# A change to a kernel

A Trainium2 kernel in Tile. Each change is traced through the code before it is run; then its result is given, and at the end why.

## The inputs

From the reference program:

~~~python
D_MODEL = 1024
BATCH = 1
SEQ = 2048
DEPTH = 1
DEC_BATCH = 8
DEC_SEQ = 16
PAST_LEN = 2048
CHUNK = 64
MIX_WIDTH = D_MODEL
M_WIDTH = MIX_WIDTH // 2
S_WIDTH = MIX_WIDTH - M_WIDTH
M_HEADS = 4
M_DK = M_WIDTH // M_HEADS
M_DV = M_DK
S_GROUPS = 4
CONV_W = 3
D_FF = 4 * D_MODEL
N_MOD = 6
EPS = 1e-6
OFF_Q = 0
OFF_K = OFF_Q + M_WIDTH
OFF_V = OFF_K + M_WIDTH
OFF_O = OFF_V + M_WIDTH
OFF_I = OFF_O + M_WIDTH
OFF_F = OFF_I + M_HEADS
OFF_B = OFF_F + M_HEADS
OFF_C = OFF_B + S_WIDTH
OFF_X = OFF_C + S_WIDTH
N_IN = OFF_X + S_WIDTH
kernel_name = "hybrid_mlstm_shortconv_streaming_step"
_drawn_inputs = setup_inputs
def setup_inputs(seed: int = 0) -> dict:
    key = jax.random.key(seed)
    ks = jax.random.split(key, 20)
    d = D_MODEL
    def nrm(k, shape, s):
        return s * jax.random.normal(k, shape, jnp.float32)
    b_in = nrm(ks[12], (DEPTH, N_IN), 0.02).at[:, OFF_F:OFF_B].add(jnp.linspace(3.0, 6.0, M_HEADS))
    return {
        "x_prompt": nrm(ks[0], (BATCH, SEQ, d), 1.0),
        "x_sample": nrm(ks[1], (DEC_BATCH, DEC_SEQ, d), 1.0),
        "c_prompt": nrm(ks[2], (BATCH, d), 1.0),
        "c_sample": nrm(ks[3], (DEC_BATCH, d), 1.0),
        "state_C": nrm(ks[4], (DEPTH, DEC_BATCH, M_HEADS, M_DK, M_DV), 0.1),
        "state_n": nrm(ks[5], (DEPTH, DEC_BATCH, M_HEADS, M_DK), 0.1),
        "state_m": nrm(ks[6], (DEPTH, DEC_BATCH, M_HEADS), 0.5),
        "state_conv": nrm(ks[7], (DEPTH, DEC_BATCH, CONV_W - 1, S_WIDTH), 1.0),
        "w_ada": nrm(ks[8], (DEPTH, d, N_MOD * d), 0.5 * d ** -0.5),
        "b_ada": nrm(ks[9], (DEPTH, N_MOD * d), 0.02),
        "g_norm1": 1.0 + nrm(ks[10], (DEPTH, d), 0.02),
        "w_in": nrm(ks[11], (DEPTH, d, N_IN), d ** -0.5),
        "b_in": b_in,
        "conv_w": nrm(ks[13], (DEPTH, CONV_W, S_WIDTH), CONV_W ** -0.5),
        "g_mix_out": 1.0 + nrm(ks[14], (DEPTH, MIX_WIDTH), 0.02),
        "w_out": nrm(ks[15], (DEPTH, MIX_WIDTH, d), MIX_WIDTH ** -0.5),
        "g_norm2": 1.0 + nrm(ks[16], (DEPTH, d), 0.02),
        "w_up": nrm(ks[17], (DEPTH, d, D_FF), d ** -0.5),
        "w_down": nrm(ks[18], (DEPTH, D_FF, d), D_FF ** -0.5),
        "g_final": 1.0 + nrm(ks[19], (d,), 0.02),
    }
def setup_inputs(seed=0):
    import zlib
    import numpy as np
    out = dict(_drawn_inputs(seed))
    spreads = {}
    factors = {'g_mix_out': 21.699, 'g_norm2': 6.222, 'g_final': 7.906}
    for name, (base, spread) in spreads.items():
        noise = np.random.default_rng([zlib.crc32(name.encode()), seed]).standard_normal(out[name].shape)
        drawn = base * np.exp(spread * noise) if base else spread * noise
        out[name] = __import__('jax').numpy.asarray(drawn.astype(out[name].dtype))
    for name, factor in factors.items():
        out[name] = (out[name] * factor).astype(out[name].dtype)
    return out
~~~

## The kernel

This version passes the check below. Parts that the changes do not touch are left out, as marked.

~~~python
from contextlib import ExitStack, nullcontext
import numpy as np
import concourse.bass as bass
import concourse.tile as tile
from concourse import mybir
from concourse._compat import with_exitstack
F32 = mybir.dt.float32
F32R = mybir.dt.float32r
AF = mybir.ActivationFunctionType
ALU = mybir.AluOpType
ADD, SUB, MUL, MAX, MIN = ALU.add, ALU.subtract, ALU.mult, ALU.max, ALU.min
D = 1024
KT = 8
H = 4
NB = 8
TS = 16
EPS = 1e-6
NTOK = 2048
BLOCKS = [(0, 384, False), (384, 256, True), (640, 384, False), (1024, 384, False),
          (1408, 384, False), (1792, 384, False)]
HALVES = [(0, 364), (364, 364), (728, 364), (1092, 364), (1456, 360), (1816, 360)]
HN = 364
# ... lines 23 to 27 left out
QUAD = ((0, 0), (0, 1), (1, 1), (1, 0))
# ... lines 29 to 37 left out
def tile_hybrid(ctx: ExitStack, tc: tile.TileContext, xT, cst, early, rows_in, vgb, wada,
                wq, wk, wo, wvg, wbcx, wout, wup, wdown, cn_in, conv_in,
# ... lines 40 to 44 left out
    dram = ctx.enter_context(tc.tile_pool(name="dram", bufs=1, space=DRAM))
    acc5 = const.tile([128, 384], F32, name="acc5")
    pA = ctx.enter_context(ExitStack())
    wraw = pA.enter_context(tc.tile_pool(name="wraw", bufs=4))
    wsp = pA.enter_context(tc.tile_pool(name="wsp", bufs=3))
    nrm = pA.enter_context(tc.tile_pool(name="nrm", bufs=1))
    psm = pA.enter_context(tc.tile_pool(name="psm", bufs=NAT, space=PSUM))
# ... lines 52 to 60 left out
    W = {}
    def wload(key, src, shape, eng):
        n = int(np.prod(shape))
        raw = wraw.tile([128, 1040], F32, name="wraw", tag="wraw")
        nc.sync.dma_start(raw[:, :n], src)
        hi = wsp.tile([128, 1040], F32R, name="whi", tag="whi")
        lo = wsp.tile([128, 1040], F32R, name="wlo", tag="wlo")
        act.activation(hi[:, :n], raw[:, :n], AF.Copy)
        ins = eng.tensor_tensor(lo[:, :n], raw[:, :n], hi[:, :n].bitcast(F32), SUB).ins
        W[key] = tuple(z[:, :n].rearrange("p (a b) -> p a b", a=shape[0]) for z in (hi, lo))
        return ins
    sched = []
    def load(key, src, shape, eng=dve):
        sched.append(("load", (key, src, shape, eng)))
    def run(fn, *args):
        sched.append(("run", (fn, args)))
    def emit(ahead):
        loads = [e[1] for e in sched if e[0] == "load"]
        done = 0
        def fetch(upto):
            nonlocal done
            while done < min(upto, len(loads)):
                key, src, shape, eng = loads[done]
                if shape is None:
                    ada_load(*src)
                elif done < 3:
                    wload(key, src, shape, eng)
                else:
                    with tc.high_priority():
                        wload(key, src, shape, eng)
# ... lines 91 to 100 left out
    def mm3(out, lh, rh, first, last):
        pe.matmul(out, lh[0], rh[0], start=first, stop=False)
        pe.matmul(out, lh[0], rh[1], start=False, stop=False)
        pe.matmul(out, lh[1], rh[0], start=False, stop=last)
    def newton(out, v, y0, t, z=None, first=True):
        if first:
            dve.tensor_tensor(t, y0, y0, MUL)
        dve.scalar_tensor_tensor(t, t, -0.5, v, MUL, MUL)
        dve.scalar_tensor_tensor(out, t, 1.5, y0 if z is None else z, ADD, MUL)
    epst = const.tile([128, 1], F32, name="epst")
    dve.memset(epst, EPS)
    def rstd_parts(ps, n, scale):
        v = nrm.tile([128, 384], F32, name="rv", tag="rv")[:, :n]
        y0 = nrm.tile([128, 384], F32, name="ry", tag="ry")[:, :n]
        t = nrm.tile([128, 384], F32, name="rt", tag="rt")[:, :n]
        act.activation(y0, ps, AF.Ln, scale=scale, bias=epst)
        dve.tensor_scalar(v, ps, scale, EPS, MUL, ADD)
        act.activation(y0, y0, AF.Exp, scale=-0.5)
        act.activation(t, y0, AF.Square)
        return v, y0, t
    def sq_split(sq, n):
        hi = nrm.tile([128, 384], F32R, name="sqhi", tag="rt")[:, :n]
        lo = nrm.tile([128, 384], F32R, name="sqlo", tag="rv")[:, :n]
        act.activation(hi, sq, AF.Copy)
        dve.tensor_tensor(lo, sq, hi.bitcast(F32), SUB)
        return hi, lo
    def colsum(hl, n):
        ps = psm.tile([128, 512], F32, name="rms", tag="at")[:, :n]
        pe.matmul(ps, onesr, hl[0], start=True, stop=False)
        pe.matmul(ps, onesr, hl[1], start=False, stop=True)
        return ps
    def sq_add(acc, xk, first, n, eng=pool):
        if first:
            act.activation(acc, xk, AF.Square)
        else:
            sq = nrm.tile([128, 384], F32, name="sq", tag="sq", bufs=2)[:, :n]
            act.activation(sq, xk, AF.Square)
            eng.tensor_tensor(acc, acc, sq, ADD)
    def sumsq(xt, n, eng=pool, keep=False):
        acc = acc5[:, :n] if keep else nrm.tile([128, 384], F32, name="sacc", tag="sacc")[:, :n]
        for k in range(KT):
            sq_add(acc, xt[:, k, :n], k == 0, n, eng)
        return acc
    def rms_from(acc, n, out, split=False):
# ... lines 145 to 149 left out
        v, y0, t = rstd_parts(ps, n, 1.0 / D)
        newton(out, v, y0, t, first=False)
    def rtile(n):
        return nrm.tile([128, 384], F32, name="rbca", tag="rbca")[:, :n]
    def modulate(xt, r, c0, c1, npr, vA, vB, hi, lo, on_act=False):
        n = c1 - c0
        np_ = min(c1, npr) - c0
        for k in range(KT):
# ... lines 158 to 161 left out
            elif np_ > 0:
# ... lines 163 to 167 left out
            act.activation(hi[:, k, c0:c1], t, AF.Copy)
            dve.tensor_tensor(lo[:, k, c0:c1], t, hi[:, k, c0:c1].bitcast(F32), SUB)
# ... lines 170 to 179 left out
    pa = pA.enter_context(tc.tile_pool(name="pa", bufs=1))
    ctx.enter_context(tc.manual_schedule(engines={mybir.EngineType.PE}))
    x1s = [dram.tile([128, KT * n], F32, name=f"x1s{i}") for i, (_, n, _) in enumerate(BLOCKS)]
    x1r = [dram.tile([128, n], F32, name=f"x1r{i}") for i, (_, n, _) in enumerate(BLOCKS)]
    def seg(t0, n):
        return slice(KT * t0, KT * (t0 + n))
    def load_x(i):
        t0, n, _ = BLOCKS[i]
# ... lines 188 to 210 left out
    def ada_load(grp, s, raw=None):
        if raw is None:
            raw = pa.tile([128, 1032], F32, name="araw", tag=("araw", "cs0", "cs1")[s % 3])[:, :1024]
        nc.sync.dma_start(raw, wada[grp * 16 + s])
        W["ada", grp, s] = raw
    def ada_step(grp, s):
# ... lines 217 to 219 left out
        raw = W["ada", grp, s]
        for j in range(4):
            pe.matmul(adaps[half][32 * j:32 * j + 32], scs[:, k, :], raw[:, j * 256:j * 256 + 256],
                      start=(k == 0), stop=(k == KT - 1), tile_position=(0, 32 * j))
    def ada_end(grp, half):
# ... lines 225 to 233 left out
        for v2 in range(2):
            v = grp * 2 + v2
            src = pt[:, :, 64 * v2:64 * v2 + 64].rearrange("p b (j x) -> p j b x", j=2)[:, :, :, 0:9]
            dve.tensor_tensor(modT[:, v, ks].rearrange("p (j b) r -> p j b r", j=2), src,
# ... lines 238 to 263 left out
    def mod1(i, cuts):
        t0, n, smp = BLOCKS[i]
        npr = n - 128 if smp else n
        hi = pa.tile([128, KT, 384], F32R, name="hhi", tag="hhi")
        lo = pa.tile([128, KT, 384], F32R, name="hlo", tag="hlo")
        hcur[i] = (hi, lo)
        for c0, c1 in zip(cuts, cuts[1:]):
            modulate(xs[i], hcur["r", i], c0, c1, npr, 1, 0, hi, lo, i == 2)
    def mmtile(n):
        return psm.tile([128, 512], F32, name="mm", tag="mm", bufs=NMM)[:, :n]
    def proj(h, key, n, ps=None, k0=0, k1=KT, order=tuple(range(KT))):
        w = W[key]
# ... lines 276 to 281 left out
    def plan_block(i):
# ... lines 283 to 299 left out
        def begin_s():
            if smp:
                Z["cs"] = {}
                css = [pa.tile([128, 1032], F32, name="cs", tag=nm) for nm in ("araw", "cs0", "cs1")]
                css.append(xfull[i][:, 2048:3080])
                for hh in range(H):
                    cs = css[hh].rearrange("p (b e) -> p b e", b=NB)
                    with tc.issue_after(state["mark"]):
# ... lines 308 to 313 left out
        def vg(half, t, kks=(0, 1), tag="mm"):
# ... lines 315 to 318 left out
            sl = slice(t * 128, t * 128 + 128)
            for kk in kks:
                w = W["vg", i, half, kk]
                for k in range(4 * kk, 4 * kk + 4):
                    mm3(ps[:, :260], (h[0][:, k, sl], h[1][:, k, sl]), (w[0][:, k % 4], w[1][:, k % 4]),
# ... lines 324 to 331 left out
        def gates1():
# ... lines 333 to 339 left out
            dve.scalar_tensor_tensor(Z["lf"], fg, 0.0, e1, MIN, SUB)
        def gates2():
# ... lines 342 to 357 left out
            if smp:
                for b in range(NB):
                    sl = slice(npr + TS * b, npr + TS * b + TS)
                    dve.tensor_tensor_scan(M[:, sl], LF[:, sl], LI[:, sl], sm[:, b:b + 1], ADD, MAX)
# ... lines 362 to 366 left out
            dve.tensor_tensor(A, LI, Bc, SUB)
            dve.tensor_tensor(NM, Bc, M[:, :n], SUB)
            for c in range(npr // 128):
                sl = slice(c * 128, c * 128 + 128)
                mp = mprev if c == 0 else M[:, c * 128 - 1:c * 128]
                dve.tensor_scalar(NG[:, sl], NM[:, sl], mp, None, ADD)
# ... lines 373 to 386 left out
        def gates3():
            pt = psm.tile([128, 3, 3, 4], F32, name="pt", tag="at")
            for t in range(nt):
                sl = slice(t * 128, t * 128 + 128)
                pe.transpose(pt[:, t, 0, :], Z["A"][:, sl], ident[:4, :4])
                pe.transpose(pt[:, t, 1, :], Z["M"][:, sl], ident[:4, :4])
# ... lines 393 to 403 left out
        def qproj(hh):
            ps = proj(Z["h"], ("q", i, hh), n)
            Z["am"] = act.activation(Z["qT"][:, hh, :n], ps, AF.Identity, bias=bch[:, 0, hh:hh + 1]).ins
# ... lines 407 to 413 left out
        def hd_pre(c):
            if c:
                with tc.issue_after(Z["mark"]):
                    return hd_pre_(c)
            hd_pre_(c)
        def hd_pre_(c):
            sl = slice(c * 128, c * 128 + 128)
            smpc = c * 128 >= npr
            bc = pa.tile([128, 2, H, 128], F32, name="bc", tag="bc", bufs=2)
            for w in range(2):
                src = Z["scr"][:, w, sl]
                nc.gpsimd.dma_start(bc[:, w], src.unsqueeze(0).to_broadcast([128, 4, 128]))
# ... lines 426 to 428 left out
            Z["hd", c] = dict(X=X, gb=bc[:, 1], sl=sl, smpc=smpc)
            if c:
                hd_exp(c)
        def hd_exp(c):
            X, gb = Z["hd", c]["X"], Z["hd", c]["gb"]
            with tc.issue_after(Z["am"]):
# ... lines 435 to 437 left out
        def hd_s(c):
            Y = Z["hd", c]
            sl, kT, qT = Y["sl"], Z["kT"], Z["qT"]
            Y["qg"] = pa.tile([128, H, 128], F32, name="qg", tag="qg")
            Z["mark"] = state["mark"] = pool.tensor_tensor(Y["qg"], qT[:, :, sl], Y["gb"], MUL).ins
            pkt = psm.tile([128, H, 128], F32, name="pkt", tag="at")
            for hh in range(H):
                pe.transpose(pkt[:, hh], kT[:, hh, sl], ident)
            pS = psm.tile([128, H, 128], F32, name="pS", tag="at")
            for hh in range(H):
                pe.matmul(pS[:, hh], kT[:, hh, sl], qT[:, hh, sl], start=True, stop=True)
# ... lines 449 to 454 left out
            if Y["smpc"]:
                Y["km"] = []
                for e in range(2):
                    km = (kT, qT)[e][:, :, 256:384]
                    pool.tensor_tensor(km, kw, bmask[:, e:e + 1].unsqueeze(2).to_broadcast([128, H, 128]), MUL)
                    Y["km"].append(km)
# ... lines 461 to 470 left out
        def hd_num_(c, heads):
            Y = Z["hd", c]
            smpc, qg, sW = Y["smpc"], Y["qg"], Y["sW"]
            for hh in heads:
                pr, j = hh // 2, hh % 2
                if j == 0:
                    Y["pn"].append(psm.tile([128, 2, 129], F32, name="pn", tag="at"))
# ... lines 478 to 484 left out
                if smpc:
                    for e in range(2):
                        for p in range(4):
                            sl = slice(32 * p, 32 * p + 32)
                            pe.matmul(pn[sl, j], qz[:, e, sl], Z["cs"][hh][:, 2 * p + e],
# ... lines 490 to 494 left out
                hp = slice(2 * pr, 2 * pr + 2)
                den, ssq, hn = Y["den"], Y["ssq"], Y["hn"]
                dve.tensor_tensor(den[:, hp], pn[:, :, 128], Z["cols"][:, c, 1, hp], MAX)
                dve.scalar_tensor_tensor(den[:, hp], pn[:, :, 128], -1.0, den[:, hp], MUL, MAX)
                act.activation(hn[:, hp], pn[:, :, 0:128], AF.Copy)
                for h2 in (2 * pr, 2 * pr + 1):
                    act.activation(sW[:, h2], hn[:, h2], AF.Square, accum_out=ssq[:, h2:h2 + 1])
        def hd_norm_(c):
            Y = Z["hd", c]
# ... lines 504 to 517 left out
        def hd_upd(c, heads, q=0):
            Y = Z["hd", c]
            kw, gb = Y["kw"], Y["gb"]
            if Y["smpc"]:
                hh, cs = heads[0], Z["cs"][heads[0]]
                for b0 in (4 * q, 4 * q + 2):
                    pu = psm.tile([128, 2, 129], F32, name="pu", tag="at")
                    sl = slice(16 * b0, 16 * b0 + 32)
                    for j in range(2):
                        pe.matmul(pu[:, j], Y["km"][j][sl, hh], Z["vext"][sl, c, hh], start=True, stop=True,
# ... lines 528 to 546 left out
        def hd_out(c):
            Y = Z["hd", c]
            sl = Y["sl"]
# ... lines 550 to 553 left out
            dve.tensor_tensor(val, ph, Z["sig"][:, :, sl], MUL)
            act.activation(Z["mhi"][:, 0:4, sl], val, AF.Copy)
            pool.tensor_tensor(Z["mlo"][:, 0:4, sl], val, Z["mhi"][:, 0:4, sl].bitcast(F32), SUB)
        def cx(g):
            ps = proj(Z["h"], ("x", i, g), n)
            Z["xv"] = pa.tile([128, 384], F32, name="xv", tag="xv")[:, :n]
            Z["am"] = act.activation(Z["xv"], ps, AF.Identity, bias=bch[:, 5, g:g + 1]).ins
        def cc(g):
# ... lines 562 to 571 left out
            if smp:
                us = pa.tile([128, NB, TS + 2], F32, name="us", tag="us")
                dve.tensor_copy(us[:, :, 0:2], Z["cvs"][:, g])
                dve.scalar_tensor_tensor(us[:, :, 2:TS + 2], ps[:, npr:n].rearrange("p (b s) -> p b s", b=NB),
                                         bch[:, 4, g:g + 1],
                                         xv[:, npr:n].rearrange("p (b s) -> p b s", b=NB), ADD, MUL)
                nc.sync.dma_start(sconv_o[:, g], us[:, :, TS:TS + 2])
                ys = yc[:, npr:n].rearrange("p (b s) -> p b s", b=NB)
                dve.tensor_scalar(ys, us[:, :, 0:TS], convw[:, g, 0:1], None, MUL)
                for j in (1, 2):
                    dve.scalar_tensor_tensor(ys, us[:, :, j:j + TS], convw[:, g, j:j + 1], ys, MUL, ADD)
# ... lines 583 to 585 left out
        def cb_(g):
# ... lines 587 to 589 left out
            sq = nrm.tile([128, 384], F32, name="csq", tag="sq", bufs=2)[:, :n]
            act.activation(sq, yb, AF.Square)
            Z["yb"], Z["csq"] = yb, sq_split(sq, n)
# ... lines 593 to 598 left out
        def cend_(g):
            yb = Z["yb"]
            p2 = colsum(Z["csq"], n)
            v, y0, t = rstd_parts(p2, n, 1.0 / 128)
            dve.scalar_tensor_tensor(yb, yb, gmix[:, 4 + g:5 + g], y0, MUL, MUL)
            newton(yb, v, y0, t, yb, first=False)
            ia = act.activation(Z["mhi"][:, 4 + g, :n], yb, AF.Copy)
            iv = (dve if g == 3 else pool).tensor_tensor(Z["mlo"][:, 4 + g, :n], yb, Z["mhi"][:, 4 + g, :n].bitcast(F32), SUB)
            Z["last"] = (ia.ins, iv.ins)
        def mod1_after():
            with tc.issue_after(Z["last"][0]), tc.issue_after(Z["last"][1]):
                mod1(i + 1, [0, BLOCKS[i + 1][1]])
        def stats1_after():
            with tc.issue_after(Z["am"]):
# ... lines 613 to 624 left out
        def at(pos, fn, *a):
            sides.setdefault(pos, []).append((fn, a))
# ... lines 627 to 652 left out
        late = []
# ... lines 654 to 663 left out
        else:
# ... lines 665 to 674 left out
            for hh in range(4):
                for q in range(2):
                    if hh < 2:
                        at(s0 + 10 + 2 * hh + q, hd_upd, 1, [hh], q)
                    else:
                        late.append((hd_upd, 1, [hh], q))
# ... lines 681 to 690 left out
        if i == 0:
            run(warm)
            order = [0, 8, 1, 9, 2, 10, 11, 3, 12, 13, 14, 15, None, 4, 5]
            for s in order:
                if s is None:
                    run(first_mod, 1)
                elif s < 8:
                    run(vg, s % 2, s // 2, (0,), "at" if s % 2 else "mm")
                else:
                    run(ada_step, 0, s)
            load(("vg", 0, 1, 1), wvg[3], (4, 260))
            for half in range(2):
                for t in range(nt):
                    unit(vg, half, t, (1,))
        else:
            for half in range(2):
                for kk in range(2):
                    load(("vg", i, half, kk), wvg[half * 2 + kk], (4, 260))
                for t in range(nt):
                    unit(vg, half, t)
        for ch in "k0 q0 k1 q1 o0 k2 q2 k3 q3 o1 o2 o3".split():
            wt, fn = dict(k=(wk, kproj), q=(wq, qproj), o=(wo, oproj))[ch[0]]
            load((ch[0], i, int(ch[1])), wt[int(ch[1])], (KT, 128))
            unit(fn, int(ch[1]))
        for g in range(4):
            for nm, off, fn in (("x", 2, cx), ("c", 1, cc), ("b", 0, cb)):
                load((nm, i, g), wbcx[3 * g + off], (KT, 128), pool if nm == "c" else dve)
                unit(fn, g)
        load(("w", i, 0), wout[0], (KT, 128))
        run(outp, 0, 0, 7)
        run(cend, 3)
        load(("w", i, 1), wout[1], (KT, 128))
        run(outp, 1, 0, 7)
        load(("w", i, 2), wout[2], (KT, 128))
        run(outp, 2, 0, 2)
        run(outp, 0, 7, 8)
        run(outp, 1, 7, 8)
        run(outp, 2, 2, 8)
        if not last:
            run(mod1_after)
        for c in range(3, KT):
            load(("w", i, c), wout[c], (KT, 128), pool if c % 3 == 2 else dve)
            run(outp, c, 0, 8)
            if late:
                run(*late.pop(0))
        run(fin)
    def stats2_end(i):
        t0, n, _ = BLOCKS[i]
        r = rtile(n)
        rms_from(hcur["acc2", i], n, r)
        nc.sync.dma_start(x1r[i], r)
# ... lines 742 to 754 stand in the diff
        act.activation(y0, ps, AF.Ln, scale=1.0 / D, bias=epst)
        dve.tensor_scalar(v, ps, 1.0 / D, EPS, MUL, ADD)
        act.activation(y0, y0, AF.Exp, scale=-0.5)
        act.activation(t, y0, AF.Square)
        newton(r, v, y0, t, first=False)
    B = {}
    NP = len(HALVES) // 2
    us = [[dram.tile([128, 4, 7 * HALVES[2 * p][1]], F32, name=f"us{p}_{g}") for g in range(4)] for p in range(NP)]
    wsu = [dram.tile([128, 4, 512], F32, name=f"wsu{j}") for j in range(16)]
    wsd = [dram.tile([128, 4, 2048], F32, name=f"wsd{g}") for g in range(4)]
    def pieces(t0, n):
        for i, (b0, bn, _) in enumerate(BLOCKS):
            lo, hi = max(t0, b0), min(t0 + n, b0 + bn)
            if lo < hi:
                yield i, lo - b0, hi - lo, lo - t0
    def segments(t0, n):
        cuts = sorted({t0, t0 + n, *(c for c in (SPLIT, SPLIT + NB * TS) if t0 < c < t0 + n)})
        return [(a - t0, b - t0, SPLIT <= a < SPLIT + NB * TS) for a, b in zip(cuts, cuts[1:])]
    def split_w(key, src, n, bufs):
        hi = B["wl"].tile([128, n], F32R, name="whi", tag="whi", bufs=bufs)
        lo = B["wl"].tile([128, n], F32R, name="wlo", tag="wlo", bufs=bufs)
        act.activation(hi, src, AF.Copy)
        dve.tensor_tensor(lo, src, hi.bitcast(F32), SUB)
        W[key] = tuple(z.rearrange("p (a b) -> p a b", b=128) for z in (hi, lo))
    ORDER = (1, 6, 5, 7, 2, 3, 4)
    PLACE = {1: 0, 2: 1, 4: 2}
    SUMS = {5: 0, 6: 1, 7: 2, 3: 3}
    def wtile():
        return B["wr"].tile([128, 512], F32, name="wraw", tag="wraw", bufs=10)
    def fetch_w(p, j):
        raw = W["raw", p, j] = {}
        names = (("a", 0), ("a", 3), ("a", 2), ("a", 1)) if p == 0 else [("s", i) for i in ORDER]
        for kind, i in names:
            raw[kind, i] = wtile()
            if kind == "a":
                src = wup[j][:, i * 512:i * 512 + 512]
            elif i in PLACE:
                src = wup[j][:, PLACE[i] * 512:PLACE[i] * 512 + 512]
            else:
                src = wsu[j][:, SUMS[i]]
            nc.sync.dma_start(raw[kind, i], src)
    def prep_w(p, j, q):
        raw = W["raw", p, j]
        i = ORDER[q]
        if p == 0:
# ... lines 800 to 806 stand in the diff
            elif i == 7:
                comb(7, raw["a", 0], raw["a", 3], SUB)
            elif i == 3:
                comb(3, raw["a", 1], raw["s", 6], SUB)
            elif i in PLACE:
                raw["s", i] = raw["a", PLACE[i]]
        split_w((p, j, i), raw["s", i], 512, 8)
    def sums_down(z):
        g, cq = z // 4, z % 4
        if "sd" not in B:
            B["sd"] = B["stg"].tile([128, 5, 4, HN], F32, name="stg", tag="stg").rearrange("p a b c -> p (a b c)")
            B["sdn"] = 0
        base = 2048 * (B["sdn"] % 2)
        B["sdn"] += 1
        r = B["sd"][:, base:base + 2048].rearrange("p (a b) -> p a b", a=4)
        t = B["sd"][:, 4096:6144].rearrange("p (a b) -> p a b", a=4)
        sl = slice(512 * cq, 512 * cq + 512)
        nc.sync.dma_start(r, wdown[4 * g:4 * g + 4, :, sl].rearrange("a p b -> p a b"))
        dve.tensor_tensor(t[:, 0], r[:, 3], r[:, 2], ADD)
# ... lines 826 to 832 stand in the diff
            pe.matmul(out, lh, rh, start=first and z == 0, stop=z == len(seq) - 1, skip_group_check=not first)
    def open_up():
        pA.close()
        up = B["up"] = ctx.enter_context(ExitStack())
        def p(name, **kw):
# ... lines 838 to 844 stand in the diff
        soon = p("bh16", bufs=1)
        B["h"] = {i: soon if i in (1, 6) else late for i in ORDER}
        B["ps"] = p("bps", bufs=1, space=PSUM)
# ... lines 848 to 853 stand in the diff
        for c in range(2):
            t0, _ = HALVES[2 * p + c]
# ... lines 856 to 863 stand in the diff
        x = B["st"][:, c + 2 * kh, :, :n]
        eng = pool if (c, kh) == (0, 1) else dve
        eng.tensor_tensor(x, x, B["r"][:, c, :n].unsqueeze(1).to_broadcast([128, 4, n]), MUL)
        for a, b, smp in segments(t0, n):
            if smp:
                for v, op in ((4, MUL), (3, ADD)):
                    z4 = x[:, :, a:b].rearrange("p k (b s) -> p k b s", b=NB)
                    m4 = modT[:, v, 4 * kh:4 * kh + 4, 1:9].unsqueeze(3).to_broadcast([128, 4, NB, TS])
                    dve.tensor_tensor(z4, z4, m4, op)
            else:
                for k in range(4):
                    kk = 4 * kh + k
                    act.activation(x[:, k, a:b], x[:, k, a:b], AF.Identity, scale=modT[:, 4, kk, 0:1],
                                   bias=modT[:, 3, kk, 0:1])
    def stage_sum(p, z):
        n = HALVES[2 * p][1]
        b11, b12, b21, b22, t2 = (B["st"][:, j, :, :n] for j in range(5))
        o, x, y = ((b12, b12, b11), (t2, b22, b12), (b11, t2, b11), (b21, b21, t2))[z]
        dve.tensor_tensor(o, x, y, SUB)
    def stage_split(p, q):
        n = HALVES[2 * p][1]
# ... lines 885 to 901 stand in the diff
            if i == 1:
                act.activation(c21, bk, AF.Copy)
            elif i == 2:
                act.activation(c11, bk, AF.Relu)
            else:
                o, x = {6: (c21, c21), 5: (c12, c21), 7: (c22, c12), 3: (c12, c12), 4: (c21, c21)}[i]
# ... lines 908 to 920 stand in the diff
        B["up"].close()
        def p(name, **kw):
            return ctx.enter_context(tc.tile_pool(name=name, reuse_waits="tile", **kw))
        B["acc"] = p("dacc", bufs=1)
        B["y"] = p("dy", bufs=1)
        B["nb"] = p("dnb", bufs=1)
        B["uc"] = p("duc", bufs=1)
# ... lines 928 to 966 stand in the diff
            a = B["a", p, i, cd]
            dve.tensor_tensor(a, a, ps, ADD)
    def y_load(p):
        n = HALVES[2 * p][1]
        y = B["y"].tile([128, 2, KT, n], F32, name="y", tag="y")
        B["yt"] = y
        for c in range(2):
            t0, _ = HALVES[2 * p + c]
            for i, off, ln, at in pieces(t0, n):
                src = x1s[i].rearrange("p (k t) -> p k t", k=KT)
                nc.sync.dma_start(y[:, c, :, at:at + ln], src[:, :, off:off + ln])
    def combine(p, cd, i):
        a = {i: B["a", p, i, cd] for i in ORDER if ("a", p, i, cd) in B}
        if i == 6:
            dve.tensor_tensor(a[6], a[6], a[1], ADD)
        elif i == 7:
            dve.tensor_tensor(a[7], a[7], a[6], ADD)
            dve.tensor_tensor(a[6], a[6], a[5], ADD)
            dve.tensor_tensor(a[5], a[5], a[7], ADD)
            close(p, cd, 1, 1, a[5])
        elif i == 2:
            dve.tensor_tensor(a[1], a[1], a[2], ADD)
            close(p, cd, 0, 0, a[1])
        elif i == 3:
            dve.tensor_tensor(a[3], a[3], a[6], ADD)
            close(p, cd, 1, 0, a[3])
    def gate(p, cd, ch, mh, z):
        t0, n = HALVES[2 * p + ch]
        for c2 in range(2):
            k = 4 * mh + 2 * cd + c2
            y = B["yt"][:, ch, k]
            for b0, b1, smp in segments(t0, n):
                d, yy = z[:, c2, b0:b1], y[:, b0:b1]
                if smp:
                    t = B["nb"].tile([128, 128], F32, name="gs", tag="gs")
                    t3 = t.rearrange("p (b s) -> p b s", b=NB)
                    dve.tensor_tensor(t3, d.rearrange("p (b s) -> p b s", b=NB),
                                      modT[:, 5, k, 1:9].unsqueeze(2).to_broadcast([128, NB, TS]), MUL)
# ... lines 1005 to 1011 stand in the diff
            y = B["yt"][:, ch, 4 * mh + 2 * cd + c2]
            if (p, ch) not in B["ssk"]:
                B["ssk"].add((p, ch))
# ... lines 1015 to 1031 stand in the diff
        rstd_into(ps, v, y0, t, r)
        y = B["yt"]
        for q in range(4):
            for k in (2 * q, 2 * q + 1):
                dve.scalar_tensor_tensor(y[:, ch, k], y[:, ch, k], gf[:, k:k + 1], r, MUL, MUL)
            nc.sync.dma_start(yT[:, KT * t0 + 2 * q * n:KT * t0 + (2 * q + 2) * n],
                              y[:, ch, 2 * q:2 * q + 2].rearrange("p k t -> p (k t)"))
    def phase_b():
        late = open_up()
        hl = ("2hi", "2lo", "7hi", "3hi", "3lo", "4hi", "4lo", "7lo", "5lo", "5hi")
        for z in hl:
            late.tile([128, 4, HN], F32R, name=f"h{z}", tag=f"h{z}")
        ups = [(p, j) for p in range(NP) for j in range(16)]
        stage_load(0)
        fetch_w(0, 0)
        parts = ((0, 0), (1, 0), (1, 1), (0, 1))
        for c, kh in parts:
            stage_mod(0, c, kh)
        for z in (0, 1):
            stage_sum(0, z)
        for q in range(7):
            if q == 3:
                stage_sum(0, 2)
            if q == 6:
                stage_sum(0, 3)
# ... lines 1057 to 1081 stand in the diff
                if nxt:
                    prep_w(*nxt, q)
                if q == 1 and before:
                    before()
                for fn, args in plan.get(p, {}).get((j, q), ()):
                    fn(*args)
                if z == 0 and q == 2:
                    stats_last()
            up_unit(p, j, between)
        B["sums"]()
# ... lines 1092 to 1123 stand in the diff
                           (pa, "qT", 1536, 1), (pa, "sig", 1536, 1), (pl, "mlo", 3072, 3)):
        z = pl_.tile([128, w], F32, name=nm, tag=nm, bufs=2 if nm == "x" else 1)
        spots += [z[:, j * 1024:j * 1024 + 1024] for j in range(c_)]
    spots.append(pa.tile([128, 2, H, 128], F32, name="bc", tag="bc", bufs=2).rearrange("p a b c -> p (a b c)"))
    for s in range(8):
        ada_load(0, s, spots[s])
    w0lo = None
    for half in range(2):
        ins = wload(("vg", 0, half, 0), wvg[half * 2], (4, 260), dve if half else pool)
        w0lo = w0lo or ins
    for s in range(8, 16):
        if s == 13:
            wload(("vg", 0, 0, 1), wvg[1], (4, 260), pool)
        ada_load(0, s, spots[s])
    nc.sync.dma_start(vgbc, vgb.to_broadcast([128, 520]))
    stats1(0)
    for s in range(8):
        if s == 4:
            stats1_end(0)
            xh = pl.tile([128, KT, 384], F32, name="mhi", tag="mhi")
            for k in range(4):
                mark = dve.tensor_tensor(xh[:, k], xs[0][:, k], hcur["r", 0], MUL).ins
            with tc.issue_after(mark):
                dve.tensor_scalar(nbo, bch[:, 2, :], -1.0, None, MUL)
        ada_step(0, s)
    def first_mod(half):
        with tc.high_priority():
            first_mod_(half)
    def first_mod_(half):
        ada_end(0, half)
        if half == 0:
            hcur[0] = tuple(pa.tile([128, KT, 384], F32R, name=nm, tag=nm) for nm in ("hhi", "hlo"))
        hi, lo = hcur[0]
        ks = slice(4 * half, 4 * half + 4)
        for c0 in (0, 128, 256):
            cs_ = slice(c0, c0 + 128)
            for k in range(4 * half, 4 * half + 4):
                dve.tensor_scalar(xh[:, k, cs_], xh[:, k, cs_], modT[:, 1, k, 0:1], modT[:, 0, k, 0:1], MUL, ADD)
            act.activation(hi[:, ks, cs_], xh[:, ks, cs_], AF.Copy)
            dve.tensor_tensor(lo[:, ks, cs_], xh[:, ks, cs_], hi[:, ks, cs_].bitcast(F32), SUB)
        if half == 0:
            with tc.issue_after(w0lo):
                for k in range(4, KT):
                    pool.tensor_tensor(xh[:, k], xs[0][:, k], hcur["r", 0], MUL)
    def warm():
        z = psm.tile([128, 512], F32, name="warm", tag="at")
        for _ in range(10):
            pe.matmul(z[:, :128], ones, ones, start=True, stop=True)
    run(first_mod, 0)
    for i in range(len(BLOCKS)):
        plan_block(i)
# ... lines 1175 to 1178 left out
def _layout(inp):
    f = {k: np.asarray(v) for k, v in inp.items()}
# ... lines 1181 to 1183 left out
    xT = np.concatenate([x[t0:t0 + n].reshape(n, KT, 128).transpose(2, 1, 0).reshape(128, KT * n)
                         for t0, n, _ in BLOCKS], 1)
# ... lines 1186 to 1197 left out
    for hf in range(2):
# ... lines 1199 to 1201 left out
        halves.append(m.reshape(2, 4, 128, 260).transpose(0, 2, 1, 3).reshape(2, 128, 1040))
# ... lines 1203 to 1207 left out
    wup = np.stack([u6[kh, :, :, mh].transpose(2, 1, 0, 3) for mh, kh in QUAD], 2).reshape(16, 128, 2048)
    d7 = f["w_down"][0].reshape(2, 4, 4, 128, 2, 4, 128)
    wdown = np.stack([d7[kh, :, :, :, mh].transpose(0, 2, 3, 1, 4) for mh, kh in QUAD], 1).reshape(16, 128, 2048)
# ... lines 1211 to 1225 left out
    arrs = dict(xT=xT, cst=cst, early=early, rows_in=rows, vgb=vgb, wada=wada, wq=wq, wk=wk, wo=wo, wvg=wvg,
                wbcx=bcx, wout=wout, wup=wup, wdown=wdown, cn_in=cn, conv_in=conv)
    return {k: np.ascontiguousarray(v) for k, v in arrs.items()}
# ... lines 1229 to 1241 left out
def kernel(**inputs):
# ... lines 1243 to 1248 left out
    args = [nc.dram_tensor(k, a.shape, _mybir.dt.from_np(a.dtype), kind="ExternalInput").ap()
            for k, a in arrays.items()]
# ... lines 1251 to 1255 left out
~~~

## The check

Each version is built for the chip and then run in the instruction-level simulator with its race detector on. The run must end, and the outputs must be finite and agree with the reference within bounds. A version can fail by a data race, a semaphore race, a deadlock, NaN or inf, wrong values, a read of memory that it has not written, or a refusal by the build. The simulator fills memory that was never written with NaN and refuses most reads of bytes that still belong to an earlier tile. Tile gives a tile its slot at its first write; tiles of one tag take their slots in the order in which the code first writes them, while other ready work may be reordered; a deadlock over slots is found when the kernel is built.

## Change 1, to the kernel above

~~~diff
--- before.py
+++ after.py
@@ -742,13 +742,10 @@
     def stats_last():
         i = len(BLOCKS) - 1
         n = BLOCKS[i][1]
-        nb, ps_ = B["nb"], B["ps"]
+        ps_ = B["ps"]
         ps = ps_.tile([128, 512], F32, name="st", tag="bk0", bufs=2)[:, :n]
         pe.matmul(ps, ones, acc5[:, :n], start=True, stop=True)
-        v = nb.tile([128, 384], F32, name="bv", tag="bv")[:, :n]
-        y0 = nb.tile([128, 384], F32, name="by", tag="by")[:, :n]
-        t = nb.tile([128, 384], F32, name="bt", tag="bt")[:, :n]
-        r = nb.tile([128, 384], F32, name="br", tag="br")[:, :n]
+        v, y0, t, r = (wtile()[:, :n] for _ in range(4))
         rstd_into(ps, v, y0, t, r)
         nc.sync.dma_start(x1r[i], r)
     def rstd_into(ps, v, y0, t, r):
@@ -800,7 +797,7 @@
             def comb(i, x, y, op):
                 t = raw["s", i] = wtile()
                 dve.tensor_tensor(t, x, y, op)
-                nc.sync.dma_start(wsu[j][:, SUMS[i]], t)
+                nc.gpsimd.dma_start(wsu[j][:, SUMS[i]], t)
             if i == 6:
                 comb(5, raw["a", 3], raw["a", 2], ADD)
                 comb(6, raw["s", 5], raw["a", 0], SUB)
@@ -826,7 +823,7 @@
         dve.tensor_tensor(t[:, 2], r[:, 0], r[:, 3], SUB)
         dve.tensor_tensor(t[:, 1], t[:, 0], r[:, 0], SUB)
         dve.tensor_tensor(t[:, 3], r[:, 1], t[:, 1], SUB)
-        nc.sync.dma_start(wsd[g][:, :, sl], t)
+        nc.gpsimd.dma_start(wsd[g][:, :, sl], t)
     def mm12(out, w, x, first):
         seq = [(w[k][a], x[k][b]) for k in range(len(w)) for a, b in ((0, 0), (0, 1), (1, 0))]
         for z, (lh, rh) in enumerate(seq):
@@ -838,7 +835,6 @@
             return up.enter_context(tc.tile_pool(name=name, reuse_waits="tile", **kw))
         B["wr"] = p("bwr", bufs=1)
         B["ct"] = p("bct", bufs=2)
-        B["nb"] = p("bnb", bufs=1)
         late, soon = p("bh", bufs=1), None
         B["stg"] = p("bstg", bufs=1)
         B["wl"] = p("bwl", bufs=1)
@@ -848,6 +844,7 @@
         return late
     def stage_load(p):
         n = HALVES[2 * p][1]
+        eng = nc.sync if p else nc.gpsimd
         st = B["stg"].tile([128, 5, 4, HN], F32, name="stg", tag="stg")
         r = B["stg"].tile([128, 2, HN], F32, name="rst", tag="rst")
         B["st"] = st
@@ -856,8 +853,8 @@
             for i, off, ln, at in pieces(t0, n):
                 src = x1s[i].rearrange("p (k t) -> p k t", k=KT)
                 for kh in range(2):
-                    nc.sync.dma_start(st[:, c + 2 * kh, :, at:at + ln], src[:, 4 * kh:4 * kh + 4, off:off + ln])
-                nc.sync.dma_start(r[:, c, at:at + ln], x1r[i][:, off:off + ln])
+                    eng.dma_start(st[:, c + 2 * kh, :, at:at + ln], src[:, 4 * kh:4 * kh + 4, off:off + ln])
+                eng.dma_start(r[:, c, at:at + ln], x1r[i][:, off:off + ln])
         B["r"] = r
     def stage_mod(p, c, kh):
         t0, n = HALVES[2 * p + c]
@@ -885,17 +882,18 @@
         i = ORDER[q]
         src = B["st"][:, {1: 0, 6: 4, 5: 1, 7: 0, 2: 2, 4: 2, 3: 3}[i], :, :n]
         hp = B["h"][i]
-        hi, lo = (hp.tile([128, 4, HN], F32R, name=f"h{i}{z}", tag=f"h{i}{z}")[:, :, :n] for z in ("hi", "lo"))
+        hi, lo = (hp.tile([128, 4, HN], F32R, name=f"h{i}{z}", tag=f"h{i}{z}", bufs=1 + (i == 1))[:, :, :n]
+                  for z in ("hi", "lo"))
         act.activation(hi, src, AF.Copy)
-        (pool if q > 4 else dve).tensor_tensor(lo, src, hi.bitcast(F32), SUB)
-        B["hc", i] = (hi, lo)
+        dve.tensor_tensor(lo, src, hi.bitcast(F32), SUB)
+        B["hc", p, i] = (hi, lo)
     def up_unit(p, j, between):
         n = HALVES[2 * p][1]
         ct = B["ct"].tile([128, 7, n], F32, name="ct", tag="ct")
         banks = [B["ps"].tile([128, 512], F32, name=f"bk{z}", tag=f"bk{z}", bufs=2)[:, :n] for z in range(4)]
         c11, c12, c21, c22 = (ct[:, z] for z in (0, 1, 2, 3))
         for q, i in enumerate(ORDER):
-            w, h = W[p, j, i], B["hc", i]
+            w, h = W[p, j, i], B["hc", p, i]
             bk = banks[{1: 0, 2: 0, 6: 1, 3: 1, 5: 2, 7: 3, 4: 3}[i]]
             mm12(bk, [(w[0][:, k], w[1][:, k]) for k in range(4)], [(h[0][:, k], h[1][:, k]) for k in range(4)],
                  i not in (2, 4))
@@ -908,13 +906,13 @@
                 dve.tensor_tensor(o, x, bk, ADD)
             between(q)
         act.activation(ct[:, 1:4], ct[:, 1:4], AF.Relu)
-        act.activation(ct[:, 0:4], ct[:, 0:4], AF.Square)
+        B["mark"] = act.activation(ct[:, 0:4], ct[:, 0:4], AF.Square).ins
         def sums():
             dve.tensor_tensor(c12, c12, c11, SUB)
             dve.tensor_tensor(ct[:, 4], c22, c12, SUB)
             dve.tensor_tensor(ct[:, 5], ct[:, 4], c11, SUB)
             dve.tensor_tensor(ct[:, 6], c21, ct[:, 4], SUB)
-            nc.sync.dma_start(us[p][j // 4][:, j % 4], ct.rearrange("p a b -> p (a b)"))
+            nc.gpsimd.dma_start(us[p][j // 4][:, j % 4], ct.rearrange("p a b -> p (a b)"))
         B["sums"] = sums
     SLOT = {1: 0, 2: 2, 3: 3, 5: 1, 6: 4, 7: 5, 4: 6}
     def open_down():
@@ -928,39 +926,45 @@
         B["wr"] = p("dwr", bufs=1)
         B["wl"] = p("dwl", bufs=1)
         B["ps"] = p("dps", bufs=1, space=PSUM)
-    def d_fetch(p, g, q):
+    def d_fetch(p, g, q, e):
         n = HALVES[2 * p][1]
-        i = ORDER[q]
+        i, gg = ORDER[q], 2 * g + e
         raw = B["uc"].tile([128, 4, HN], F32, name="ur", tag="ur", bufs=2)[:, :, :n]
-        nc.sync.dma_start(raw, us[p][g][:, :, SLOT[i] * n:SLOT[i] * n + n])
+        nc.sync.dma_start(raw, us[p][gg][:, :, SLOT[i] * n:SLOT[i] * n + n])
         w = B["wr"].tile([128, 2048], F32, name="wraw", tag="wraw", bufs=2)
-        nc.sync.dma_start(w, wdown[4 * g + PLACE[i]] if i in PLACE else wsd[g][:, SUMS[i]])
-        W["dr", p, g, q] = raw, w
-    def d_prep(p, g, q):
+        nc.sync.dma_start(w, wdown[4 * gg + PLACE[i]] if i in PLACE else wsd[gg][:, SUMS[i]])
+        W["dr", p, g, q, e] = raw, w
+    def d_prep(p, g, q, e):
         n = HALVES[2 * p][1]
-        raw, w = W["dr", p, g, q]
-        split_w((p, g, q, 0), w[:, 0:1024], 1024, 4)
+        raw, w = W["dr", p, g, q, e]
+        split_w((p, g, q, e, 0), w[:, 0:1024], 1024, 4)
         hi = B["uc"].tile([128, 4, HN], F32R, name="uhi", tag="uhi", bufs=2)[:, :, :n]
         lo = B["uc"].tile([128, 4, HN], F32R, name="ulo", tag="ulo", bufs=2)[:, :, :n]
         act.activation(hi, raw, AF.Copy)
         dve.tensor_tensor(lo, raw, hi.bitcast(F32), SUB)
-        split_w((p, g, q, 1), w[:, 1024:2048], 1024, 4)
-        B["uh", p, g, q] = (hi, lo)
-    def d_mul(p, g, q, cd, mid=None):
+        split_w((p, g, q, e, 1), w[:, 1024:2048], 1024, 4)
+        B["uh", p, g, q, e] = (hi, lo)
+    def d_bank(n):
+        return B["ps"].tile([128, 2, 512], F32, name="dn", tag="dn", bufs=4)[:, :, :n]
+    def d_mul(p, g, q, e, cd, mid=None):
         n = HALVES[2 * p][1]
         i = ORDER[q]
-        w, x = W[p, g, q, cd], B["uh", p, g, q]
-        ps = B["ps"].tile([128, 2, 512], F32, name="dn", tag="dn", bufs=3)[:, :, :n]
+        w, x = W[p, g, q, e, cd], B["uh", p, g, q, e]
+        if e == 0:
+            B["dn", cd] = d_bank(n)
+        ps = B["dn", cd]
         for c2 in range(2):
-            mm12(ps[:, c2], [(w[0][:, 4 * c2 + k], w[1][:, 4 * c2 + k]) for k in range(4)],
-                 [(x[0][:, k], x[1][:, k]) for k in range(4)], True)
+            seq = [(w[a][:, 4 * c2 + k], x[b][:, k]) for k in range(4) for a, b in ((0, 0), (0, 1), (1, 0))]
+            for z, (lh, rh) in enumerate(seq):
+                pe.matmul(ps[:, c2], lh, rh, start=z == 0 and e == 0, stop=z == len(seq) - 1 and e == 1)
             if mid and c2 == 0:
                 mid()
-        if g == 3 and i == 4:
+        if e == 0:
+            return
+        if g == 1 and i == 4:
             with tc.high_priority():
-                close(p, cd, 0, 1, ps, True)
-            return
-        if g == 0:
+                close(p, cd, 0, 1, ps)
+        elif g == 0:
             B["a", p, i, cd] = B["acc"].tile([128, 2, HN], F32, name=f"a{i}{cd}", tag=f"a{i}{cd}")[:, :, :n]
             act.activation(B["a", p, i, cd], ps, AF.Copy)
         else:
@@ -1005,7 +1009,7 @@
                     dve.tensor_tensor(yy, yy, t, ADD)
                 else:
                     dve.scalar_tensor_tensor(yy, d, modT[:, 5, k, 0:1], yy, MUL, ADD)
-    def close(p, cd, ch, mh, z, late=False):
+    def close(p, cd, ch, mh, z):
         n = HALVES[2 * p + ch][1]
         gate(p, cd, ch, mh, z)
         for c2 in range(2):
@@ -1015,17 +1019,17 @@
                 B["ss", ch] = B["nb"].tile([128, HN], F32, name=f"ss{ch}", tag=f"ss{ch}")[:, :n]
                 act.activation(B["ss", ch], y, AF.Square)
                 continue
-            sq = B["nb"].tile([128, HN], F32, name="bsq", tag="bsq", bufs=2)[:, :n]
+            sq = B["nb"].tile([128, HN], F32, name="bsq", tag="bsq", bufs=4)[:, :n]
             act.activation(sq, y, AF.Square)
-            if late and cd and p == NP - 1:
-                B["more"].append(sq)
+            if (ch, mh, cd) in ((0, 1, 1), (1, 0, 1)) and p == NP - 1:
+                B["more", ch].append(sq)
             else:
                 pool.tensor_tensor(B["ss", ch], B["ss", ch], sq, ADD)
     def final(p, ch):
         t0, n = HALVES[2 * p + ch]
         nb = B["nb"]
-        ps = B["ps"].tile([128, 512], F32, name="st", tag="st", bufs=2)[:, :n]
-        parts = [B["ss", ch], *(B["more"] if p == NP - 1 and ch == 0 else [])]
+        ps = d_bank(n)[:, 0]
+        parts = [B["ss", ch], *(B["more", ch] if p == NP - 1 else [])]
         for z, sq in enumerate(parts):
             pe.matmul(ps, ones, sq, start=z == 0, stop=z == len(parts) - 1)
         v, y0, t, r = (nb.tile([128, HN], F32, name=f"f{z}", tag=f"f{z}", bufs=2)[:, :n] for z in "vytr")
@@ -1057,25 +1061,28 @@
             stage_split(0, q)
             prep_w(0, 0, q)
         plan = {0: {}, 1: {}}
-        for p, z in ((0, plan[0]), (1, plan[1])):
-            mods = ((10, 3), (11, 3), (12, 3), (13, 3)) if p == 0 else ((13, 1), (13, 4), (14, 1), (14, 3))
+        for p, z in plan.items():
+            mods = ((9, 3), (10, 3), (11, 3), (12, 3)) if p == 0 else ((12, 3), (12, 6), (13, 2), (13, 5))
             for at_, (c, kh) in zip(mods, parts):
                 z[at_] = [(stage_mod, (p + 1, c, kh))]
-            for at_, k in zip(((14, 0), (14, 2)) if p == 0 else ((14, 5), (14, 6)), (0, 1)):
-                z.setdefault(at_, []).append((stage_sum, (p + 1, k)))
-            for q in range(7):
-                z[15, q] = [(stage_sum, (p + 1, {3: 2, 6: 3}[q]))] if q in (3, 6) else []
-                z[15, q].append((stage_split, (p + 1, q)))
+            z[14, 0] = [(stage_sum, (p + 1, 0))]
+            z[14, 1] = [(stage_sum, (p + 1, 1))]
+            z[14, 3] = [(stage_split, (p + 1, 0))]
+            z[14, 5] = [(stage_sum, (p + 1, 2))]
+            for q in range(1, 7):
+                z[15, q] = [(stage_split, (p + 1, q))]
+            z[15, 5].append((stage_sum, (p + 1, 3)))
         sums = 0
         B["sums"] = None
         for z, (p, j) in enumerate(ups):
             nxt = ups[z + 1] if z + 1 < len(ups) else None
             if nxt:
                 fetch_w(*nxt)
-            if p + 1 < NP and j == (8, 11)[p]:
+            if p + 1 < NP and j == (7, 11)[p]:
                 B.pop("sd", None)
-                stage_load(p + 1)
-            if (p == 1 and j < 11 and j % 2 == 0) or (p == 2 and j < 15 and sums < 16):
+                with tc.issue_after(B["mark"]):
+                    stage_load(p + 1)
+            if (p == 1 and j < 11 and j % 2 == 0) or (p == 2 and j % 8 in (0, 1, 3, 4, 6)):
                 sums_down(sums)
                 sums += 1
             def between(q, p=p, j=j, nxt=nxt, before=B["sums"]):
@@ -1092,32 +1099,33 @@
         assert sums == 16
         open_down()
         B["ssk"] = set()
-        B["more"] = []
-        ds = [(p, g, q) for p in range(NP) for g in range(4) for q in range(7)]
+        B["more", 0], B["more", 1] = [], []
+        ds = [(p, g, q, e) for p in range(NP) for g in range(2) for q in range(7) for e in range(2)]
         d_fetch(*ds[0])
         d_fetch(*ds[1])
         d_prep(*ds[0])
-        for z, (p, g, q) in enumerate(ds):
+        for z, (p, g, q, e) in enumerate(ds):
+            i = ORDER[q]
             end = z + 1 == len(ds)
             if z + 2 < len(ds):
                 d_fetch(*ds[z + 2])
-            if g == 3 and q == 0:
+            if (g, q, e) == (1, 0, 0):
                 y_load(p)
-            if g == 3 and ORDER[q] == 4:
+            if g and i == 4 and e == 0:
                 for cd in range(2):
                     a = B["a", p, 4, cd]
                     dve.tensor_tensor(a, a, B["a", p, 7, cd], ADD)
                     gate(p, cd, 0, 1, a)
-            d_mul(p, g, q, 0)
+            d_mul(p, g, q, e, 0)
             if not end:
                 d_prep(*ds[z + 1])
-            if g == 3:
-                combine(p, 0, ORDER[q])
-            d_mul(p, g, q, 1, (lambda: final(p, 1)) if end else None)
-            if g == 3:
-                combine(p, 1, ORDER[q])
-            if p and g == 0 and q in (0, 1):
-                final(p - 1, q)
+            if g and e:
+                combine(p, 0, i)
+            d_mul(p, g, q, e, 1, (lambda: final(p, 1)) if end else None)
+            if g and e:
+                combine(p, 1, i)
+            if p and (g, q) == (0, 1):
+                final(p - 1, e)
         final(NP - 1, 0)
     spots = []
     for pl_, nm, w, c_ in ((pa, "hhi", 3072, 3), (pa, "hlo", 3072, 3), (pl, "x", XW, 3), (pa, "kT", 1536, 1),
~~~

### Trace

1. The diff in order.
 - `stats_last`: its v, y0, t, r move from pool `bnb` to four `wtile()` slots (tag `wraw`, 10 bufs).
 - `comb`, `sums_down` and `sums` stores move to the gpsimd queue.
 - `open_up` drops pool `bnb`.
 - `stage_load`: gpsimd queue for p=0.
 - `stage_split`: `h1hi`/`h1lo` get two buffers, the key becomes `B["hc", p, i]`, lo is always on dve.
 - `up_unit` records `B["mark"]`.
 - `d_fetch`/`d_prep`/`d_mul` gain `e`; two K groups accumulate in one `dn` tile, 4 bufs; tag `st` goes.
 - `close`/`final`: `bsq` 4 bufs, `B["more", ch]`, final takes a `dn` tile.
 - `phase_b`: new plan positions, load at j=7, new `sums_down` schedule, new down loop.

2. `stats_last` in the `wraw` slots. It runs at `z == 0 and q == 2`, after `prep_w(0, 1, 2)`. Width 384 fits 512. Unit 0 made 8 tiles (4 raw, sums 5, 6, 7, 3), all consumed by its seven preps before the loop. Unit 1 then holds 4 raw tiles plus sums 5 and 6: six. Four more make ten, exactly the count. Next is `comb(7, raw["a", 0], raw["a", 3], SUB)` at q=3. Can it starve? Under a strict rotation its slot would be that of `raw["a", 0]`, which it reads itself. The slots are taken from a free pool, however, so any released one serves: sum 5 has had its split at q=2 and its store needs nothing later; v, y0, t end with newton, r with its DMA. None of these waits on comb 7. It closes on the free-pool allocation.

3. Order inside `stats_last`: Ln writes y0, then v, Exp on y0, Square into t, newton into r, DMA to `x1r[5]`. Every tile is written before it is read. `x1r[5]` is read by `stage_load(2)` at p=1, j=11, after the write in program order, and it is a tracked DRAM tile.

4. The gpsimd queue. All moved DMAs copy F32 to F32 between SBUF and DRAM, with no transpose, which the Trainium skill's DMA page allows on SWDGE. Does another queue break the order of `wsu`, `wsd`, `us` writes and their sync reads? The same page warns that a queue does not order a DMA that reads what an earlier DMA wrote and that the completion semaphore does; Tile places those for DRAM tiles. Writes precede reads in the code: `wsu` in p=0, reads from p=1; `us` and `wsd` before `open_down`. Closed.

5. Double-buffered h1. Can h1 of p+1 clobber the old one? `z[14, 3]` runs `stage_split(p+1, 0)` while unit j=15 of p still needs h1. Two slots and the p in the key keep them apart: `up_unit` reads `B["hc", p, 1]`. For q=1..6, `between(q)` follows the matmuls with `ORDER[q]` in j=15, the last readers, so one buffer suffices. At p=1, the third h1 takes the slot of p=0's, finished.

6. Stage sums against splits. Sum 0: b12 -= b11; sum 1: t2 = b22 - b12; sum 2: b11 = t2 - b11; sum 3: b21 -= t2. Split q0 needs raw b11: (14,3) precedes sum 2 at (14,5). Split q1 needs t2: after (14,1). q3 needs the new b11: (15,3). q4 needs raw b21: (15,4), before sum 3, appended after split q5 at (15,5). q6 needs the new b21: (15,6). Modulation ends at (12,3) for p=0 and (13,5) for p=1, before (14,0); loads come at j=7 and j=11. The order holds.

7. `sums_down` count. p=1: j=0,2,4,6,8,10, six. p=2: j%8 in (0,1,3,4,6), so 0,1,3,4,6,8,9,11,12,14, ten. The assert on 16 holds. The `stg` slot: the sums tile is popped at p=1 j=11, after j=10's use; stage(2) last reads at p=1 j=15, and p=2 j=0 takes a new tile. `issue_after(B["mark"])` has a mark from unit 6; it constrains only instructions on the ScalarE, so the sync DMAs gain no cycle.

8. Space, up phase. Dropped: 4 × 1536 = 6144 bytes. Added: 2 × 5824 = 11648. Visible pools: wr 20480, ct 20384, late 58240, soon 34944, stg plus rst 32032, wl 32768; total 198848 of about 212992. That leaves 14144 for persistent tiles whose sizes are mostly left out. Those named in the printed code (acc5 1536, modT of 6×8×9 values, some 128-wide constants) are small. The total cannot be completed; no overflow shows.

9. PSUM in the down phase. `dn`: 2 banks × 4 bufs = 8 banks, replacing 6 + 2. Each c2 lies in its own 2 KiB bank, so does a second start clear a partial sum? The PSUM page of the Trainium skill says a start clears the whole bank × quadrants; here each bank gets one start, at `z == 0 and e == 0`, and no other group. e=1 continues without start, and `B["dn", cd]` keeps cd 0 and 1 in different tiles. Correct sums.

10. q=0: A, B; q=1: C, D at e=0, then `final(p-1, 0)` takes A's slot after its evacuation, e=1 finishes C and D, and `final(p-1, 1)` takes B's. q=2 waits for two of these slots to be released. At the end, mid-call `final(2, 1)` runs with cd 0 and cd 1 live and two slots from q=5 free. PE follows code order, and no evacuation depends on a later matmul. No cycle.

11. Indices. gg = 2g+e runs 0..3 for `us[p][gg]`, `wsd[gg]`, `wdown[4*gg + PLACE[i]]` up to 14. Weight keys `(p, g, q, e, cd)` are written by `split_w` before use. `B["a"]` is created for every i at g=0, e=1; at g=1 it is added to before `combine`. For i=4, a4 + a7 is gated at e=0, with a7 final since q=3, and the remaining bank is closed at e=1. Each contribution enters once.

12. Held squares. On p=2, `bsq` sequence: ch1 cd0 two, M1, M2 held at i=3 cd1, ch0 cd0 two in the first slots, then `final(2, 1)` releases M1, M2 before N1, N2. `final(2, 0)` reads N1, N2. `ss1` was created at i=7 and `ss0` at i=2, before any held square. Four buffers suffice; nothing is dropped or counted twice.

13. Reuse across p: `y_load(p)` at g=1 q=0 follows both finals of p-1 at g=0 q=1, so `y` and `ss` are free.

14. Forecast. The riskiest new access is the four `wtile` slots of `stats_last`, closed by free-pool allocation with ten slots and releases that need nothing later. Second is the SBUF sum, whose unseen part seems to fit. No fault was found, so a pass is expected.

Verdict before the run: it passes the check (chance of passing: 80 in 100).

### Result

The version passed the check. It also gave the right result on a Trainium2 chip.

## Why change 1 passed

A near version was refused by the build:

~~~text
AssertionError: matmul output free dimension mismatch: expected 360 (rhs free dimension), but got 364
  line 1184, in tile_hybrid: phase_b()
  line 1097, in phase_b: up_unit(p, j, between)
  line 898, in up_unit: mm12(bk, [(w[0][:, k], w[1][:, k]) for k in range(4)], [(h[0][:, k], h[1][:, k]) for k in range(4)],
  line 830, in mm12: pe.matmul(out, lh, rh, start=first and z == 0, stop=z == len(seq) - 1, skip_group_check=not first)
~~~

From that version to this one:

~~~diff
--- before.py
+++ after.py
@@ -887,5 +887,5 @@
         act.activation(hi, src, AF.Copy)
         dve.tensor_tensor(lo, src, hi.bitcast(F32), SUB)
-        B["hc", i] = (hi, lo)
+        B["hc", p, i] = (hi, lo)
     def up_unit(p, j, between):
         n = HALVES[2 * p][1]
@@ -894,5 +894,5 @@
         c11, c12, c21, c22 = (ct[:, z] for z in (0, 1, 2, 3))
         for q, i in enumerate(ORDER):
-            w, h = W[p, j, i], B["hc", i]
+            w, h = W[p, j, i], B["hc", p, i]
             bk = banks[{1: 0, 2: 0, 6: 1, 3: 1, 5: 2, 7: 3, 4: 3}[i]]
             mm12(bk, [(w[0][:, k], w[1][:, k]) for k in range(4)], [(h[0][:, k], h[1][:, k]) for k in range(4)],
~~~

The place most easily broken is the early split of the next pair's first operand. `z[14, 3] = [(stage_split, (p + 1, 0))]` runs inside unit j=14 of pair p, so `stage_split` publishes new h1 handles while unit j=15 of pair p has yet to read h1. `bufs=1 + (i == 1)` gives `h1hi` and `h1lo` a second slot, so that the split can run early; what keeps this right is the key: `B["hc", p, i] = (hi, lo)` with `w, h = W[p, j, i], B["hc", p, i]` makes each unit look up its own pair's handles.

The near version lacked only the p in that key. At p=1, j=15 the lookup `B["hc", 1]` returned the tiles of pair 2, whose width is `HALVES[4][1]` = 360, while `bk` was cut to `HALVES[2][1]` = 364. The message states exactly that: rhs 360 against output 364. Pairs 0 and 1 are both 364 wide, so the same wrong handle at p=0, j=15 has no width to betray it.

The deciding rule comes from the code: a Python dictionary holds the last handle stored, and a second slot does not change which handle is read. In the kernel before, splits of p+1 sat at j=15 after the matmuls of the same `ORDER[q]`, so an unkeyed entry sufficed.

The trace in hindsight. The forecast was right. Step 5 decided it: "Two slots and the p in the key keep them apart" names both protecting parts, and the near version's refusal confirms the second.

Step 12 has one unsupported phrase: ch0 cd0 squares "in the first slots". Its list also begins only at i=3: on p=2 six squares pass through the four slots before that, three at i=7 and three at i=2, because the first square of each half goes to `ss1` or `ss0` instead. Which slot is used is not fixed by the printed code; four buffers still cover two held and two passing.

Step 2 rests on a guess about free-pool slot choice, and step 8 on left-out constant sizes; the result settles that both build. Step 7's remark on `issue_after` follows the described same-engine edge.

To carry over. When a producer is moved ahead of the last consumer of the previous round, check the dictionary key that hands over the tile as well as its buffer count, and do so at the round where the width changes.
